# A change to a kernel

A Trainium2 kernel in Tile for eight cores. Each change is traced through the code before it is run; then its result is given, and at the end why.

## The inputs

From the reference program:

~~~python
D_MODEL = 1024
BATCH = 1
SEQ = 256
DEPTH = 2
RMS_EPS = 1e-6
MASK_VALUE = -1e30
LB_FLOOR = 1e-20
ATT_DK = 64
ATT_HEADS = D_MODEL // (2 * ATT_DK)
ATT_DV = 2 * ATT_DK
ATT_QK_WIDTH = ATT_HEADS * 2 * ATT_DK
ATT_V_WIDTH = ATT_HEADS * ATT_DV
ATT_BLOCK = 128
POOL_WINDOWS = (2, 4, 8, 16)
POOL_GROUPS = 4
POOL_WIDTH = D_MODEL
POOL_GW = POOL_WIDTH // POOL_GROUPS
HGRN_DK = 128
HGRN_DV = 128
HGRN_HEADS = D_MODEL // HGRN_DV
HGRN_K_WIDTH = HGRN_HEADS * HGRN_DK
HGRN_V_WIDTH = HGRN_HEADS * HGRN_DV
HGRN_CHUNK = 64
N_BRANCHES = 3
IN_SIZES = (ATT_QK_WIDTH, ATT_QK_WIDTH, ATT_V_WIDTH, POOL_WIDTH,
            HGRN_K_WIDTH, HGRN_K_WIDTH, HGRN_V_WIDTH, HGRN_V_WIDTH, N_BRANCHES * D_MODEL)
IN_COLS = sum(IN_SIZES)
PEER_HEADS = 8
PEER_DQ = 256
PEER_DHALF = PEER_DQ // 2
PEER_NKEYS = 128
PEER_NEXPERTS = PEER_NKEYS * PEER_NKEYS
PEER_TOPK = 16
PEER_TOKEN_BLOCK = 128
kernel_name = "hybrid_diffattn_pool_hgrn2_peer_adaln"
_drawn_inputs = setup_float32
def setup_float32(seed: int = 0) -> dict:
    key = jax.random.key(0)
    ks = jax.random.split(key, 19)
    D = D_MODEL
    def nrm(k, shape, scale):
        return jax.random.normal(k, shape, jnp.float32) * scale
    return {
        "x": nrm(ks[0], (BATCH, SEQ, D), 1.0),
        "c": nrm(ks[1], (BATCH, D), 1.0),
        "ada_w": nrm(ks[2], (DEPTH, D, 6 * D), 0.5 * D ** -0.5),
        "ada_b": nrm(ks[3], (DEPTH, 6 * D), 0.02),
        "norm_mix_g": 1.0 + nrm(ks[4], (DEPTH, D), 0.05),
        "w_in": nrm(ks[5], (DEPTH, D, IN_COLS), D ** -0.5),
        "diff_lambda": nrm(ks[6], (DEPTH, 4, ATT_DK), 0.1),
        "diff_subln_g": 1.0 + nrm(ks[7], (DEPTH, ATT_DV), 0.05),
        "pool_w": nrm(ks[8], (DEPTH, POOL_GROUPS, POOL_GW, POOL_GW), POOL_GW ** -0.5),
        "pool_scale": 1.0 + nrm(ks[9], (DEPTH, POOL_WIDTH), 0.05),
        "hgrn_lower_bounds": 1.0 + nrm(ks[10], (DEPTH, HGRN_K_WIDTH), 0.1),
        "hgrn_norm_g": 1.0 + nrm(ks[11], (DEPTH, HGRN_DV), 0.05),
        "w_out": nrm(ks[12], (DEPTH, D, D), D ** -0.5),
        "norm_ffn_g": 1.0 + nrm(ks[13], (DEPTH, D), 0.05),
        "peer_w_query": nrm(ks[14], (DEPTH, D, PEER_HEADS * PEER_DQ), D ** -0.5),
        "peer_sub_keys": nrm(ks[15], (DEPTH, 2, PEER_NKEYS, PEER_DHALF), PEER_DHALF ** -0.5),
        "peer_u": nrm(ks[16], (DEPTH, PEER_NEXPERTS, D), D ** -0.5),
        "peer_v": nrm(ks[17], (DEPTH, PEER_NEXPERTS, D), 1.0),
        "final_g": 1.0 + nrm(ks[18], (D,), 0.05),
    }
def setup_float32(seed=0):
    import zlib
    import numpy as np
    out = dict(_drawn_inputs(seed))
    spreads = {}
    factors = {'hgrn_lower_bounds': 26.098}
    for name, (base, spread) in spreads.items():
        noise = np.random.default_rng([zlib.crc32(name.encode()), seed]).standard_normal(out[name].shape)
        drawn = base * np.exp(spread * noise) if base else spread * noise
        out[name] = __import__('jax').numpy.asarray(drawn.astype(out[name].dtype))
    for name, factor in factors.items():
        out[name] = (out[name] * factor).astype(out[name].dtype)
    return out
def setup_inputs():
    return {k: jnp.asarray(v).astype(jnp.bfloat16) for k, v in setup_float32(0).items()}
~~~

## The kernel

This version passes the check below. Parts that the changes do not touch are left out, as marked.

~~~python
import math
import numpy as np
import ml_dtypes
import concourse.bass as bass
from concourse import mybir
ALL = ("core_a", "core_b", "hbm")
RG = [list(range(8))]
F32 = mybir.dt.float32
BF = mybir.dt.bfloat16
U32 = mybir.dt.uint32
AF = mybir.ActivationFunctionType
OP = mybir.AluOpType
AX = mybir.AxisListType
NLAYER = 2
EPS = 1e-6
LN_SHIFT = 32
LN_OFF = LN_SHIFT * math.log(2.0)
def input_shard_spec():
    return {
        "ada_w": (None, None, ALL),
        "ada_b": (None, ALL),
        "pool_w": (None, ("core_a", "core_b"), None, "hbm"),
        "pool_scale": (None, ALL),
        "hgrn_lower_bounds": (None, ALL),
        "w_out": (None, None, ALL),
        "peer_w_query": (None, None, ALL),
        "peer_u": (None, ALL, None),
        "peer_v": (None, ALL, None),
    }
# ... lines 30 to 56 left out
def kernel(tc, ins, outs):
    nc = tc.nc
    V, S, G, T, D = nc.vector, nc.scalar, nc.gpsimd, nc.tensor, nc.sync
# ... lines 60 to 68 left out
    t_iota = nc.inline_tensor(np.tile(np.arange(128, dtype=np.float32), (128, 1)).astype(bfn), name="t_iota")
    t_iota16 = nc.inline_tensor(np.tile(np.arange(16, dtype=np.float32), (128, 1)), name="t_iota16")
    from contextlib import ExitStack
    with ExitStack() as es:
        cst = es.enter_context(tc.tile_pool(name="cst", bufs=1))
        wp = es.enter_context(tc.tile_pool(name="wp", bufs=1))
        w2 = es.enter_context(tc.tile_pool(name="w2", bufs=2))
        up = es.enter_context(tc.tile_pool(name="up", bufs=4))
        ap_ = es.enter_context(tc.tile_pool(name="act", bufs=1))
        sm = es.enter_context(tc.tile_pool(name="sm", bufs=1))
        pp = es.enter_context(tc.tile_pool(name="ps", bufs=5, space=bass.MemoryType.PSUM))
        ptp = es.enter_context(tc.tile_pool(name="pt", bufs=1, space=bass.MemoryType.PSUM))
        pup = es.enter_context(tc.tile_pool(name="pu", bufs=2, space=bass.MemoryType.PSUM))
        def ps(shape=(128, 512)):
            return pp.tile([128, 512], F32, name="ps", tag="ps")
        def pt():
            return ptp.tile([128, 1024], BF, name="pt", tag="pt")
        def pu():
            return pup.tile([128, 1024], BF, name="pu", tag="pu")
        def pua():
            return pup.tile([128, 512], F32, name="pua", tag="pu")
        def gather(dst, src, **kw):
            with tc.collective(replica_groups=RG, shared_outs=[dst], sems=1) as cc:
                (r,) = cc.sems
                cc.remote_dma_broadcast_einops(dst, src, remote_sem=r, **kw)
                cc.wait_inc(r, 16, acquire=[dst])
        SYNC = mybir.DependencyInfo(mybir.DependencyClass.Sync, mybir.DependencyReason.DATA)
        NOSYNC = mybir.DependencyInfo(mybir.DependencyClass.NoSync, mybir.DependencyReason.DATA)
        def after(inst, other, info=SYNC):
            tc.add_manual_dep(inst.ins, other.ins.name, info, reason="order")
        es.enter_context(tc.manual_schedule(engines={mybir.EngineType.SP}))
        R_C, R_MG, R_FG, R_FIN, R_AB, R_PS, R_LB, R_HG, R_SG = 0, 8, 24, 40, 48, 60, 62, 64, 66
        NR = 68
        eyeb = cst.tile([128, 128], BF, name="eyeb")
        rows = cst.tile([128, 128], BF, name="rows")
        V.memset(rows[:], 0.0)
        S.dma_start(out=rows[R_C:R_C + 8, :], in_=ins["c"][:, :].rearrange("o (c p) -> (o c) p", p=128))
        S.dma_start(out=eyeb[:], in_=t_eyeb[:, :])
        S.dma_start(out=rows[R_AB:R_AB + 12, :], in_=ins["ada_b"][:, :].rearrange("l (c p) -> (l c) p", p=128))
        S.dma_start(out=rows[R_MG:R_MG + 16, :], in_=ins["norm_mix_g"][:, :].rearrange("l (c p) -> (l c) p", p=128))
        xt = ap_.tile([128, 2, 1024], BF, name="xt", tag="mga")
        S.dma_start(out=xt[:], in_=ins["x"][0].rearrange("(a p) d -> p a d", p=128))
# ... lines 111 to 116 left out
        adw = wp.tile([128, NLAYER, 8, 768], BF, name="adw", tag="v")
        def load_ada(l, gate=None):
            d = D.dma_start(out=adw[:, l], in_=ins["ada_w"][l].rearrange("(c p) n -> p c n", p=128))
            if gate is not None:
                after(d, gate)
        load_ada(0)
        pid = nc.sync.partition_id()
        xo = cst.tile([128, 2, 128], BF, name="xo")
        D.dma_start(out=xo[:], in_=ins["x"][0, :, bass.ds(pid * 128, 128)].rearrange("(a p) d -> p a d", p=128))
        pm = cst.tile([128, 8], F32, name="pm")
        D.dma_start(out=pm[:], in_=t_pm[bass.ds(pid, 1)].rearrange("o p f -> (o p) f"))
        WIN = [("hf", 5120), ("hq", 4096), ("aq", 0), ("ak", 1024), ("hg", 7168),
               ("z0", 8192), ("z1", 9216), ("z2", 10240), ("av", 2048), ("pp", 3072), ("pp2", 0), ("hi", 6144)]
        def load_wz(l, wz, lo, hi, gate=None):
            for i in (0, 1, 2, 3, 8, 9, 11, 4, 5, 6, 7)[lo:hi]:
                nm, off = WIN[i]
                n = 256 if nm == "pp" else 128
                o = (pid // 2) * 256 + off if nm == "pp" else pid * 128 + off
                d = D.dma_start(out=wz[:, :, i * 128:i * 128 + n],
                                in_=ins["w_in"][l, :, bass.ds(o, n)].rearrange("(c p) n -> p c n", p=128))
                if gate is not None:
                    after(d, gate)
                    gate = None
        def load_mix_small(l, w):
            w["pw"] = w2.tile([128, 2, 128], BF, name="pw", tag="pw")
            D.dma_start(out=w["pw"][:], in_=ins["pool_w"][l, 0].rearrange("(c p) n -> p c n", p=128))
            w["wo"] = w2.tile([128, 8, 128], BF, name="wo", tag="wo")
            D.dma_start(out=w["wo"][:], in_=ins["w_out"][l].rearrange("(c p) n -> p c n", p=128))
        def load_q():
            wq = ap_.tile([128, NLAYER, 8, 256], BF, name="wq", tag="ge")
            for l in range(NLAYER):
                W[l]["wq"] = wq[:, l]
                D.dma_start(out=wq[:, l], in_=ins["peer_w_query"][l].rearrange("(c p) n -> p c n", p=128))
                W[l]["sk"] = w2.tile([128, 2, 128], BF, name="sk", tag="sk")
                D.dma_start(out=W[l]["sk"][:], in_=ins["peer_sub_keys"][l].rearrange("h k d -> k h d"))
        def load_u(l, w, gate=None):
            w["us"] = wp.tile([128, 16, 1024], BF, name=f"u{l}", tag="u")
            for e in range(0, 16, 2):
                d = D.dma_start(out=w["us"][:, e:e + 2, :], in_=ins["peer_u"][l, e * 128:(e + 2) * 128, :].rearrange("(a b) d -> b a d", b=128))
                if gate is not None:
                    after(d, gate)
                    gate = None
        def load_v(l, w, lo, hi, gate=None):
            if lo == 0:
                w["v"] = wp.tile([128, 16, 1024], BF, name=f"v{l}", tag="v")
            for e in range(2 * lo, 2 * hi, 2):
                d = D.dma_start(out=w["v"][:, e:e + 2, :], in_=ins["peer_v"][l, e * 128:(e + 2) * 128, :].rearrange("(a b) d -> b a d", b=128))
                if gate is not None:
                    after(d, gate)
                    gate = None
        W = [dict(), dict()]
        W[0]["wz"] = wp.tile([128, 8, 1536], BF, name="wz0", tag="wz")
        load_wz(0, W[0]["wz"], 0, 2)
        load_q()
        ones32 = cst.tile([128, 128], F32, name="ones32")
        V.memset(ones32[:], 1.0)
        onesm = cst.tile([128, 128], BF, name="onesm")
        V.memset(onesm[:], 1.0 / 128)
        ones1 = cst.tile([128, 1], BF, name="ones1")
        V.memset(ones1[:], 1.0)
        one32 = cst.tile([128, 1], F32, name="one32")
        V.memset(one32[:], 1.0)
        e1 = cst.tile([128, 16], F32, name="e1")
        V.memset(e1[:], math.e)
        epst = cst.tile([128, 1], F32, name="epst")
        V.memset(epst[:], EPS)
        lnoff = cst.tile([128, 256], F32, name="lnoff")
# ... lines 184 to 187 left out
        cols = cst.tile([128, NR], F32, name="cols")
        V.tensor_copy(cols[:], ptr[:, 0:NR])
        ce = cst.tile([128, 8], F32, name="ce")
# ... lines 191 to 193 left out
        cact = cst.tile([128, 8], BF, name="cact")
        V.tensor_tensor(cact[:], ce[:], cols[:, R_C:R_C + 8], OP.mult)
        adao = cst.tile([128, NLAYER, 6], F32, name="adao")
        adall = cst.tile([128, NLAYER, 48], F32, name="adall")
        ad1 = cst.tile([128, NLAYER, 2, 8], F32, name="ad1")
        own = cst.tile([128, NLAYER, 4], F32, name="own")
        def ada_mm(l, gate=None):
            pa = pua() if gate else ps()
            for i in range(6):
                for k in range(8):
                    m_ = T.matmul(pa[:, i:i + 1], lhsT=adw[:, l, k, i * 128:(i + 1) * 128], rhs=cact[:, k:k + 1], start=(k == 0), stop=(k == 7))
                    if gate is not None and i + k == 0:
                        after(m_, gate, NOSYNC)
            return V.tensor_tensor(adao[:, l, :], pa[:, 0:6], cols[:, R_AB + 6 * l:R_AB + 6 * l + 6], OP.add)
        def ada_gather(l):
            gat = cst.tile([128, 8, 6], F32, name=f"adgat{l}")
            gather(gat[:], adao[:, l, :], repeat="R p f -> S p R f")
            return gat
        def ada_post(l, gat):
            V.tensor_copy(adall[:, l, :], gat[:].rearrange("p r f -> p (r f)"))
            for n, (scb, rg) in enumerate(((8, R_MG), (32, R_FG))):
                V.scalar_tensor_tensor(ad1[:, l, n, :], adall[:, l, scb:scb + 8], 1.0, cols[:, rg + 8 * l:rg + 8 * l + 8], OP.add, OP.mult)
            tmp = cst.tile([128, 4, 8], F32, name=f"owt{l}")
            for i, src in enumerate((ad1[:, l, 0, :], ad1[:, l, 1, :], adall[:, l, 16:24], adall[:, l, 40:48])):
                V.tensor_tensor(tmp[:, i, :], src, pm[:], OP.mult)
            V.tensor_reduce(own[:, l, :], tmp[:], AX.X, OP.add)
# ... lines 220 to 222 left out
        bias_t = cst.tile([128, 384], F32, name="bias_t")
        D.dma_start(out=bias_t[:], in_=t_bias[bass.ds(pid, 1)].rearrange("o p f -> (o p) f"))
        band = cst.tile([128, 2, 256], BF, name="band")
        D.dma_start(out=band[:], in_=t_band[bass.ds(pid, 1)].rearrange("o p (a f) -> (o p) a f", a=2))
        masks = cst.tile([128, 8, 128], BF, name="masks")
        D.dma_start(out=masks[:], in_=t_masks[:, :, :])
        lamt = sm.tile([128, NLAYER, 2, 2, 64], BF, name="lamt", tag="lg", bufs=2)
        D.dma_start(out=lamt[:], in_=ins["diff_lambda"][:, :, :].rearrange("l (a b) d -> l a b d", a=2).unsqueeze(0).broadcast_to([128, NLAYER, 2, 2, 64]))
        eye32 = cst.tile([128, 128], F32, name="eye32")
        D.dma_start(out=eye32[:], in_=t_eye[:, :])
        iota = cst.tile([128, 128], BF, name="iota")
        D.dma_start(out=iota[:], in_=t_iota[:, :])
        iota16 = cst.tile([128, 16], F32, name="iota16")
        D.dma_start(out=iota16[:], in_=t_iota16[:, :])
        fin = cst.tile([128, 1], F32, name="fin")
        fint = cst.tile([128, 8], F32, name="fint")
        V.tensor_tensor(fint[:], cols[:, R_FIN:R_FIN + 8], pm[:], OP.mult)
        V.tensor_reduce(fin[:], fint[:], AX.X, OP.add)
        lamp = sm.tile([128, NLAYER, 2, 64], F32, name="lamp", tag="lg", bufs=2)
        V.tensor_tensor(lamp[:], lamt[:, :, :, 0, :], lamt[:, :, :, 1, :], OP.mult)
        lams = cst.tile([128, NLAYER, 2], F32, name="lams")
        V.tensor_reduce(lams[:], lamp[:], AX.X, OP.add)
        S.activation(lams[:], lams[:], AF.Exp)
        nlam = cst.tile([128, NLAYER], F32, name="nlam")
        sgain = cst.tile([128, NLAYER], F32, name="sgain")
# ... lines 248 to 251 left out
        lbv = cst.tile([128, NLAYER], F32, name="lbv")
        lbm = cst.tile([128, NLAYER], F32, name="lbm")
        lb1 = cst.tile([128, NLAYER], F32, name="lb1")
        lmx = cst.tile([128, 1], F32, name="lmx")
        V.tensor_reduce(lmx[:], cols[:, R_LB:R_LB + 2], AX.X, OP.max, negate=True)
        lbe = cst.tile([128, 2], F32, name="lbe")
        lbs = cst.tile([128, 1], F32, name="lbs")
# ... lines 259 to 264 left out
        xj = sm.tile([128, 256], F32, name="xj", tag="xj", bufs=2)
# ... lines 266 to 269 left out
        st = {}
        def norm_first():
            hT = ap_.tile([128, 8, 256], BF, name="hT", tag="hT")
            for a in range(2):
                ss = sm.tile([128, 1], F32, name="ss", tag="ss")
                sq = ap_.tile([128, 1024], BF, name="sqx", tag="gr")
                S.activation(sq[:], xt[:, a, :], AF.Square, accum_out=ss[:])
                S.activation(ss[:], ss[:], AF.Ln, scale=1.0 / 1024, bias=epst[:, 0:1])
                S.activation(ss[:], ss[:], AF.Exp, scale=-0.5)
                xn = ap_.tile([128, 1024], BF, name="xn", tag="gs")
                V.tensor_scalar(xn[:], xt[:, a, :], ss[:, 0:1], None, OP.mult)
                p = pu()
                for c in range(8):
                    T.transpose(p[:, c * 128:(c + 1) * 128], xn[:, c * 128:(c + 1) * 128], eyeb[:])
                for c in range(8):
                    if (c + a) % 2:
                        st["h0"] = S.activation(hT[:, c, a * 128:(a + 1) * 128], p[:, c * 128:(c + 1) * 128], AF.Identity,
                                     scale=ad1[:, 0, 0, c:c + 1], bias=adall[:, 0, c:c + 1])
                    else:
                        V.tensor_scalar(hT[:, c, a * 128:(a + 1) * 128], p[:, c * 128:(c + 1) * 128],
                                        ad1[:, 0, 0, c:c + 1], adall[:, 0, c:c + 1], OP.mult, OP.add)
            return hT
        def ssq_cols(sq, dst):
            p = ps()
            for a in range(2):
                T.matmul(p[:, a:a + 1], lhsT=sq[:, a * 128:(a + 1) * 128], rhs=ones1[:], start=True, stop=True)
            V.tensor_copy(dst[:, 0:2], p[:, 0:2])
            V.tensor_tensor(dst[:, 2:4], p[:, 0:2], dst[:, 0:2], OP.subtract)
        def rstd_tok(q4, gelu=False):
            rt = sm.tile([128, 2], F32, name="rt", tag="rt")
            V.tensor_reduce(rt[:], q4.rearrange("p r (h a) -> p a r h", h=2), AX.XY, OP.add)
            ln = S.activation(rt[:], rt[:], AF.Ln, scale=1.0 / 1024, bias=epst[:, 0:1])
            if "gelu" in st:
                pl = S.preload_act_table_set("natural_log_exp_and_others")
                after(pl, st.pop("gelu"), NOSYNC)
                after(ln, pl, NOSYNC)
            st["rt"] = S.activation(rt[:], rt[:], AF.Exp, scale=-0.5)
            if gelu:
                pl = S.preload_act_table_set("gelu_and_others")
                after(pl, st["rt"], NOSYNC)
                st["gl"] = pl
            return rt
        def norm_exchange(x, l, n, w=None):
            msg = sm.tile([128, 260], BF, name="msg", tag="msg")
            sq = sm.tile([128, 256], BF, name="sq", tag="sq")
            S.activation(sq[:], x[:], AF.Square)
            V.tensor_scalar(msg[:, 0:256], x[:], own[:, l, n:n + 1], None, OP.mult)
            ssq_cols(sq, msg[:, 256:260])
            rec = ap_.tile([128, 8, 260], BF, name="rec", tag="gs")
            gather(rec[:], msg[:], repeat="R p f -> S p R f")
            if n == 1:
                msl = sm.tile([128, 256], BF, name="msl", tag="msl")
                V.scalar_tensor_tensor(msl[:], x[:], own[:, l, n:n + 1], msg[:, 0:256], OP.mult, OP.subtract)
                rlo = ap_.tile([128, 8, 256], BF, name="rlo", tag="gr")
                gather(rlo[:], msl[:], repeat="R p f -> S p R f")
                if l == 0:
                    st["gat"] = ada_gather(1)
            pq = []
            def scores(a):
                pq.append(ps())
                i = 0
                for lhs, wi in ((rec, 0), (rec, 1), (rlo, 0)):
                    for k in range(8):
                        st["sc"] = T.matmul(pq[a][:, 0:256], lhsT=lhs[:, k, a * 128:(a + 1) * 128], rhs=w["ws"][:, wi, k, :], start=(i == 0), stop=(i == 23))
                        i += 1
            if n == 1:
                scores(0)
            rt = rstd_tok(rec[:, :, 256:260], gelu=(n == 1))
            pr = ps()
            for a in range(2):
                dg = sm.tile([128, 128], F32, name="dg", tag="dg", bufs=2)
                V.tensor_scalar(dg[:], eye32[:], rt[:, a:a + 1], None, OP.mult)
                T.matmul(pr[:, a * 128:(a + 1) * 128], lhsT=ones32[:], rhs=dg[:], start=True, stop=True)
            rb = sm.tile([128, 256], F32, name="rb", tag="rb")
            V.tensor_copy(rb[:], pr[:, 0:256])
            if n == 1:
                scores(1)
                pq.append(rt)
            if n == 0:
                return rec, rb, rt
            hT = ap_.tile([128, 8, 256], BF, name="hT", tag="hT")
            shb = 24
            for c in range(8):
                ht = sm.tile([128, 256], F32, name="ht", tag="ht", bufs=4)
                (V if c < 2 else G).tensor_tensor(ht[:], rec[:, c, 0:256], rb[:], OP.mult)
                S.activation(hT[:, c, :], ht[:], AF.Identity, bias=adall[:, l, shb + c:shb + c + 1])
            return hT, pq, rb
        def head_norm(po, gain, gate, name):
            sq = sm.tile([128, 256], BF, name="hsq", tag="hsq", bufs=2)
            S.activation(sq[:], po[:, 0:256], AF.Square)
            p2 = ps()
            T.matmul(p2[:, 0:256], lhsT=onesm[:], rhs=sq[:], start=True, stop=True)
            r = sm.tile([128, 256], F32, name="hr", tag="hr", bufs=2)
            S.activation(r[:], p2[:, 0:256], AF.Ln, bias=epst[:, 0:1])
            S.activation(r[:], r[:], AF.Exp, scale=-0.5)
            gr = sm.tile([128, 256], F32, name="hgr", tag="hgr", bufs=2)
            V.tensor_tensor(gr[:], r[:], gate, OP.mult)
            o = sm.tile([128, 256], F32, name=name, tag=name)
            V.scalar_tensor_tensor(o[:], po[:, 0:256], gain, gr[:], OP.mult, OP.mult)
            return o
        def mixer(l, hT, w, rb, rt):
            wz = w["wz"]
            def zT(i, dst):
                for k in range(8):
                    st["z"] = T.matmul(dst, lhsT=wz[:, k, i * 128:(i + 1) * 128], rhs=hT[:, k, 0:256], start=(k == 0), stop=(k == 7))
            def scaled(dst, src):
                V.tensor_tensor(dst.rearrange("p (a b) -> p a b", a=2), src[:].rearrange("p (a b) -> p a b", a=2),
                                rb[:].unsqueeze(1).broadcast_to([128, 2, 256]), OP.mult)
# ... lines 378 to 380 left out
            zc = ap_.tile([128, 512], F32, name="zc", tag="q2a")
            if rb is None:
                V.tensor_scalar(zc[:], pfq[:], -44.0, None, OP.max)
            else:
                scaled(zc[:], pfq)
                for i in range(2):
                    V.tensor_scalar(zc[:, i * 256:(i + 1) * 256], zc[:, i * 256:(i + 1) * 256], w["shc"][:, i:i + 1], -44.0, OP.add, OP.max)
            ee = ap_.tile([128, 512], F32, name="ee", tag="q2b" if rb is None else "hT")
            rr = ap_.tile([128, 512], F32, name="rr", tag="q2c")
            for h in range(2):
# ... lines 391 to 394 left out
                if h == 0:
                    ff = ap_.tile([128, 256], F32, name="ff", tag="ff")
                    V.tensor_scalar(ff[:], rr[:, 0:256], lb1[:, l:l + 1], lbm[:, l:l + 1], OP.mult, OP.add)
                    S.activation(ff[:], ff[:], AF.Ln, scale=float(2.0 ** LN_SHIFT))
                    bc = ap_.tile([128, 256], F32, name="bc", tag="bc")
                    V.tensor_tensor_scan(bc[:], ff[:], lnoff[:], 0.0, OP.add, OP.subtract)
            kk = ap_.tile([128, 256], BF, name="kk", tag="kk")
            V.scalar_tensor_tensor(kk[:], ee[:, 0:256], lb1[:, l:l + 1], rr[:, 0:256], OP.mult, OP.mult)
            qq = ap_.tile([128, 256], BF, name="qq", tag="qq")
            G.tensor_tensor(qq[:], zc[:, 256:512], rr[:, 256:512], OP.mult)
            X = ap_.tile([128, 8, 256], BF, name="X", tag="gr")
            for li, B in enumerate((256, 128, 64, 32, 16, 8, 4, 2)):
                h = B // 2
                nb = 256 // B
                dd = sm.tile([128, 256], F32, name="dd", tag="dd", bufs=2)
                b3 = bc[:].rearrange("p (n b) -> p n b", b=B)
                d3 = dd[:].rearrange("p (n b) -> p n b", b=B)
                mid = b3[:, :, h - 1:h].broadcast_to([128, nb, h])
                eng = G if li in (2, 5) else V
                eng.tensor_tensor(d3[:, :, 0:h], mid, b3[:, :, 0:h], OP.subtract)
                eng.tensor_tensor(d3[:, :, h:B], b3[:, :, h:B], mid, OP.subtract)
                ed = sm.tile([128, 256], BF, name="ed", tag="ed", bufs=2)
                S.activation(ed[:], dd[:], AF.Exp)
                for hh, src in ((0, kk), (1, qq)):
                    eng2 = V if hh == 0 else G
                    sl = slice(hh * h, hh * h + h)
                    eng2.tensor_tensor(X[:, li, :].rearrange("p (n b) -> p n b", b=B)[:, :, sl],
# ... lines 422 to 426 left out
            qm = ap_.tile([128, 2, 256], BF, name="qm", tag="qm")
            G.memset(qm[:], 0.0)
            km = ap_.tile([128, 256], BF, name="km", tag="km")
            if rb is None:
                S.copy(qm[0:64, 0, :], pqk[0:64, 0:256])
                S.copy(qm[64:128, 1, :], pqk[64:128, 0:256])
                V.tensor_copy(km[:], pqk[:, 256:512])
            else:
                zs = sm.tile([128, 512], F32, name="zs", tag="lg", bufs=2)
# ... lines 436 to 439 left out
            zv = ap_.tile([128, 2, 512], BF, name="zv", tag="zv")
            for a in range(2):
                pv = ps()
                for k in range(8):
                    zm = T.matmul(pv[:], lhsT=hT[:, k, a * 128:(a + 1) * 128], rhs=wz[:, k, 1024:1536], start=(k == 0), stop=(k == 7))
                if rb is None:
                    S.copy(zv[:, a, :], pv[:])
                else:
                    V.scalar_tensor_tensor(zv[:, a, :], pv[:], rt[:, a:a + 1], w["shv"][:], OP.mult, OP.add)
            aT = ap_.tile([128, 3, 128], BF, name="aT", tag="aT")
            pa = pt()
            for qt in range(2):
                n = 128 * (qt + 1)
                psc = ps()
                for m in range(2):
                    T.matmul(psc[:, m * n:(m + 1) * n], lhsT=qm[:, m, qt * 128:(qt + 1) * 128], rhs=km[:, 0:n], start=True, stop=True)
                lg = sm.tile([128, 2, 256], F32, name="lg", tag="lg", bufs=2)
                V.scalar_tensor_tensor(lg[:, :, 0:n], psc[:, 0:2 * n].rearrange("p (m n) -> p m n", m=2), 0.125,
                                       bias_t[:, (0 if qt == 0 else 128):(128 if qt == 0 else 384)].unsqueeze(1).broadcast_to([128, 2, n]), OP.mult, OP.add)
                mx = sm.tile([128, 2], F32, name="mx", tag="mx", bufs=2)
                V.tensor_reduce(mx[:], lg[:, :, 0:n], AX.X, OP.max, negate=True)
                sme = sm.tile([128, 2], F32, name="sme", tag="sme", bufs=2)
                for m in range(2):
# ... lines 463 to 465 left out
                aa = sm.tile([128, 256], BF, name="aa", tag="aa", bufs=2)
                V.tensor_scalar(lg[:, 1, 0:n], lg[:, 1, 0:n], sme[:, 1:2], None, OP.mult)
                V.scalar_tensor_tensor(aa[:, 0:n], lg[:, 0, 0:n], sme[:, 0:1], lg[:, 1, 0:n], OP.mult, OP.add)
                for kt in range(qt + 1):
                    j = qt + kt
                    T.transpose(pa[:, j * 128:(j + 1) * 128], aa[:, kt * 128:(kt + 1) * 128], eyeb[:])
            S.copy(aT[:].rearrange("p a b -> p (a b)"), pa[:, 0:384])
            sig = ap_.tile([128, 4, 256], F32, name="sig", tag="ge")
            gz = ap_.tile([128, 4, 256], F32, name="gz", tag="gz")
            for half in range(2):
# ... lines 476 to 478 left out
                gv = gz[:, 2 * half:2 * half + 2, :].rearrange("p a b -> p (a b)")
                if rb is None:
                    V.tensor_scalar(gv, pg[:], -44.0, None, OP.max)
                else:
                    scaled(gv, pg)
                    for i in range(2 * half, 2 * half + 2):
# ... lines 485 to 490 left out
                S.activation(sl2, sl2, AF.Exp, scale=-1.0)
            hgs = ap_.tile([128, 256], F32, name="hgs", tag="hgs")
            G.tensor_tensor(hgs[:], gz[:, 0, :], sig[:, 0, :], OP.mult)
            g2r = ap_.tile([128, 256], F32, name="g2r", tag="g2r")
            G.tensor_tensor(g2r[:], hgs[:], sig[:, 3, :], OP.mult)
            if l == 0:
                peer_prep(0, W[0], st["z"])
                ada_mm(1, st["z"])
                peer_prep(1, W[1])
            aM = ap_.tile([128, 2, 8, 128], BF, name="aM", tag="gs")
            for a in range(2):
                ts = slice(a * 128, (a + 1) * 128)
                for hf in range(2):
                    pm_ = ps()
                    for j in range(4):
                        li = hf * 4 + j
                        if li < 7:
                            T.matmul(pm_[:, j * 128:(j + 1) * 128], lhsT=X[:, li + 1, ts], rhs=X[:, li + 1, ts], start=True, stop=True)
                        else:
                            T.matmul(pm_[:, j * 128:(j + 1) * 128], lhsT=kk[:, ts], rhs=qq[:, ts], start=True, stop=True)
                    V.tensor_tensor(aM[:, a, hf * 4:hf * 4 + 4, :], pm_[:].rearrange("p (a b) -> p a b", a=4), masks[:, hf * 4:hf * 4 + 4, :], OP.mult)
            px = ps()
            T.matmul(px[:, 0:128], lhsT=X[:, 0, 0:128], rhs=X[:, 0, 128:256], start=True, stop=True)
            aX = ap_.tile([128, 128], BF, name="aX", tag="aX")
            V.tensor_copy(aX[:], px[:, 0:128])
            pr = ps()
            for a in range(2):
                o_ = pr[:, a * 128:(a + 1) * 128]
                if a == 1:
                    T.matmul(o_, lhsT=zv[:, 0, 384:512], rhs=aX[:], start=True, stop=False)
                for li in range(8):
                    T.matmul(o_, lhsT=zv[:, a, 384:512], rhs=aM[:, a, li, :], start=(a == 0 and li == 0), stop=(li == 7))
            po = ps()
            T.matmul(po[:, 0:128], lhsT=zv[:, 0, 0:128], rhs=aT[:, 0, :], start=True, stop=True)
            T.matmul(po[:, 128:256], lhsT=zv[:, 0, 0:128], rhs=aT[:, 1, :], start=True, stop=False)
            T.matmul(po[:, 128:256], lhsT=zv[:, 1, 0:128], rhs=aT[:, 2, :], start=False, stop=True)
            ppd = ps()
            for cc in range(2):
                for a in range(2):
                    T.matmul(ppd[:, cc * 256:(cc + 1) * 256], lhsT=zv[:, a, 128 + cc * 128:256 + cc * 128], rhs=band[:, a, :], start=(a == 0), stop=(a == 1))
            pld = ap_.tile([128, 2, 256], BF, name="pld", tag="pld")
            S.copy(pld[:].rearrange("p a b -> p (a b)"), ppd[:])
            ppy = ps()
            for cc in range(2):
                T.matmul(ppy[:, 0:256], lhsT=w["pw"][:, cc, :], rhs=pld[:, cc, :], start=(cc == 0), stop=(cc == 1))
            oa = head_norm(po, sgain[:, l:l + 1], sig[:, 1, :], "oa")
            op_ = sm.tile([128, 256], F32, name="op_", tag="op_")
            V.scalar_tensor_tensor(op_[:], ppy[:, 0:256], cols[:, R_PS + l:R_PS + l + 1], sig[:, 2, :], OP.mult, OP.mult)
            G.tensor_tensor(oa[:], oa[:], op_[:], OP.add)
            orr = head_norm(pr, cols[:, R_HG + l:R_HG + l + 1], g2r[:], "orr")
            mg = ap_.tile([128, 256], BF, name="mg", tag="mg")
            st["mg"] = V.tensor_tensor(mg[:], oa[:], orr[:], OP.add)
            mga = ap_.tile([128, 8, 256], BF, name="mga", tag="mga")
            gather(mga[:], mg[:], repeat="R p f -> S p R f")
            py = ps()
            for k in range(8):
                st["py"] = T.matmul(py[:, 0:256], lhsT=w["wo"][:, k, :], rhs=mga[:, k, :], start=(k == 0), stop=(k == 7))
            score_shift(l, w)
            return py
        def sh_parts(l, off):
            shh = sm.tile([128, 2, 8], BF, name="shh", tag="shh", bufs=2)
            V.tensor_copy(shh[:, 0, :], adall[:, l, off:off + 8])
            V.tensor_tensor(shh[:, 1, :], adall[:, l, off:off + 8], shh[:, 0, :], OP.subtract)
            return shh
        def shift_z(l, w, g1, g2):
            shh = sh_parts(l, 0)
            p = pua()
            for k in range(8):
                mm_ = T.matmul(p[0:2, :], lhsT=shh[:, :, k], rhs=w["wz"][:, k, 1024:1536], start=(k == 0), stop=(k == 7))
                if k == 0:
                    after(mm_, g1, NOSYNC)
            shs = sm.tile([2, 512], F32, name="shvs", tag="shvs")
            S.copy(shs[:], p[0:2, :])
            p = pua()
            for i in range(8):
                for k in range(8):
                    mm_ = T.matmul(p[:, 2 * i:2 * i + 2], lhsT=w["wz"][:, k, i * 128:(i + 1) * 128], rhs=shh[:, :, k], start=(k == 0), stop=(k == 7))
                    if i + k == 0:
                        after(mm_, g2, NOSYNC)
            w["shc"] = cst.tile([128, 8], F32, name="shc")
            V.tensor_reduce(w["shc"][:], p[:, 0:16].rearrange("p (a b) -> p a b", b=2), AX.X, OP.add)
            p = pua()
            T.matmul(p[:], lhsT=ones32[0:2, :], rhs=shs[:], start=True, stop=True)
            w["shv"] = ap_.tile([128, 512], F32, name="shv", tag="q2b")
            S.copy(w["shv"][:], p[:])
        def peer_prep(l, w, gate=None):
            pk = pu()
            for h in range(2):
                tr = T.transpose(pk[:, h * 128:(h + 1) * 128], w["sk"][:, h, :], eyeb[:])
                if gate is not None and h == 0:
                    after(tr, gate, NOSYNC)
            skT = ap_.tile([128, 2, 128], BF, name="skT", tag="skT")
            S.copy(skT[:].rearrange("p a b -> p (a b)"), pk[:, 0:256])
            wqT = ap_.tile([128, 2, 8, 128], BF, name="wqT", tag=("mga", "gs")[l])
            for h in range(2):
                p = pu()
                for k in range(8):
                    T.transpose(p[:, k * 128:(k + 1) * 128], w["wq"][:, k, h * 128:(h + 1) * 128], eyeb[:])
                (S.copy if h else V.tensor_copy)(wqT[:, h].rearrange("p a b -> p (a b)"), p[:])
            ws = w["ws"] = ap_.tile([128, 2, 8, 256], BF, name="ws", tag="ws", bufs=2)
            for k2 in range(4):
                p = pua()
                for j in range(2):
                    for h in range(2):
                        last = T.matmul(p[:, j * 256 + h * 128:j * 256 + (h + 1) * 128], lhsT=wqT[:, h, k2 * 2 + j, :], rhs=skT[:, h, :], start=True, stop=True)
                hi, lo = (ws[:, i, 2 * k2:2 * k2 + 2, :].rearrange("p a b -> p (a b)") for i in range(2))
                S.copy(hi, p[:])
                V.tensor_tensor(lo, p[:], hi, OP.subtract)
            return last
        def score_shift(l, w):
            shh = sh_parts(l, 24)
            p = pua()
            for i in range(16):
                m_ = T.matmul(p[0:2, 0:256], lhsT=shh[:, :, i % 8], rhs=w["ws"][:, i // 8, i % 8, :], start=(i == 0), stop=(i == 15))
                if i == 0:
                    after(m_, st["py"], NOSYNC)
            shs = sm.tile([2, 256], F32, name="shs", tag="shs")
            S.copy(shs[:], p[0:2, 0:256])
            T.matmul(p[:, 256:512], lhsT=ones32[0:2, :], rhs=shs[:], start=True, stop=True)
            w["shs"] = sm.tile([128, 256], F32, name="shsb", tag="shsb")
            S.copy(w["shs"][:], p[:, 256:512])
        def peer(l, hT, pq, rb, w, x1):
            sc = ap_.tile([128, 4, 128], F32, name="sc", tag="q2a")
# ... lines 614 to 616 left out
            for a in range(16):
                p = pu()
                for c in range(8):
                    tr = T.transpose(p[:, c * 128:(c + 1) * 128], us[:, a, c * 128:(c + 1) * 128], eyeb[:])
                    if c == 0 and a > 5:
                        after(tr, st["py"] if a < 12 else st["sc"], NOSYNC)
                (S.copy if a % 2 or a > 11 else V.tensor_copy)(us[:, a, :], p[:])
            ge = ap_.tile([128, 16, 256], BF, name="ge", tag="ge")
            def uact(lo, hi, bank, gate=None):
                for a2 in range(lo, hi):
                    pa = bank()
                    for j in range(2):
                        a = a2 * 2 + j
                        for k in range(8):
                            um = T.matmul(pa[:, j * 256:(j + 1) * 256], lhsT=us[:, a, k * 128:(k + 1) * 128], rhs=hT[:, k, :], start=(k == 0), stop=(k == 7))
                            if k == 0:
                                after(um, st["sc"], NOSYNC)
                    gl = S.activation(ge[:, a2 * 2:a2 * 2 + 2, :].rearrange("p a t -> p (a t)"), pa[:], AF.Gelu)
                    if gate is not None:
                        after(gl, gate, NOSYNC)
                return um, gl
            uact(0, 5, ps)
            def top16(src, vals, idxs, n):
                s2 = sm.tile([128, 128], F32, name="s2", tag="s2", bufs=2)
                V.max(vals[:, 0:8], src)
                V.match_replace(s2[:, 0:n], vals[:, 0:8], src, -3e38)
                V.max(vals[:, 8:16], s2[:, 0:n])
                V.max_index(idxs[:, 0:8], vals[:, 0:8], src)
                return V.max_index(idxs[:, 8:16], vals[:, 8:16], s2[:, 0:n])
            def route(a):
                val = sm.tile([128, 2, 16], F32, name="val", tag="val", bufs=2)
                idx = sm.tile([128, 2, 16], U32, name="idx", tag="idx", bufs=2)
                top = sm.tile([128, 16], F32, name="top", tag="top", bufs=2)
                pos = sm.tile([128, 16], U32, name="pos", tag="pos", bufs=2)
                pck = sm.tile([128, 3, 16], BF, name="pck", tag="pck", bufs=2)
                for h in range(2):
                    top16(sc[:, a * 2 + h, :], val[:, h, :], idx[:, h, :], 128)
                cand = sm.tile([128, 112], F32, name="cand", tag="cand", bufs=2)
                cd = V.tensor_tensor(cand[:, 0:64].rearrange("p (i j) -> p i j", j=16), val[:, 0, 0:4].unsqueeze(2).broadcast_to([128, 4, 16]),
                                val[:, 1, :].unsqueeze(1).broadcast_to([128, 4, 16]), OP.add)
                if a == 1:
                    after(cd, st["ol"], NOSYNC)
                V.tensor_tensor(cand[:, 64:112].rearrange("p (i j) -> p i j", j=4), val[:, 0, 4:16].unsqueeze(2).broadcast_to([128, 12, 4]),
                                val[:, 1, 0:4].unsqueeze(1).broadcast_to([128, 12, 4]), OP.add)
                idf = sm.tile([128, 2, 16], BF, name="idf", tag="idf", bufs=2)
                V.tensor_copy(idf[:], idx[:])
                top16(cand[:], top[:], pos[:], 112)
                p4 = sm.tile([128, 2, 16], U32, name="p4", tag="p4", bufs=2)
                V.tensor_scalar(p4[:, 0, :], pos[:], 4, None, OP.logical_shift_right)
                V.tensor_scalar(p4[:, 1, :], pos[:], 2, None, OP.logical_shift_right)
                ij = sm.tile([128, 2, 16], F32, name="ij", tag="ij", bufs=2)
                V.scalar_tensor_tensor(ij[:, 0, :], p4[:, 1, :], -12.0, p4[:, 0, :], OP.add, OP.max)
                mm = sm.tile([128, 16], F32, name="mm", tag="mm", bufs=2)
# ... lines 670 to 672 left out
                nm = sm.tile([128, 1], F32, name="nm", tag="nm", bufs=2)
                V.tensor_scalar(nm[:], top[:, 0:1], -0.5, None, OP.mult)
                th = sm.tile([128, 16], F32, name="th", tag="th", bufs=2)
                st["th"] = S.activation(th[:], top[:], AF.Tanh, scale=0.5, bias=nm[:, 0:1])
                dn = sm.tile([128, 16], F32, name="dn", tag="dn", bufs=2)
                V.tensor_scalar(dn[:], th[:], -1.0, 1.0, OP.mult, OP.add)
                V.reciprocal(dn[:], dn[:])
                es_ = sm.tile([128, 1], F32, name="es_", tag="es_", bufs=2)
# ... lines 681 to 683 left out
                eq = sm.tile([128, 2, 16, 16], BF, name="eq", tag="dd", bufs=2)
# ... lines 685 to 692 left out
                pks = sm.tile([16, 3, 128], BF, name="pks", tag="pks", bufs=2)
                V.tensor_copy(pks[:].rearrange("p a b -> p (a b)"), ptk[0:16, 0:384])
                rk = sm.tile([128, 3, 16], BF, name="rk", tag="rk", bufs=2)
                gather(rk[:], pks[:], rearrange="R k f (S t) -> S (R k) f t")
                return rk
            def rows_hot(a, rk):
                ahl = sm.tile([128, 3, 16], U32, name="ahl", tag="ahl", bufs=2)
# ... lines 700 to 704 left out
                oh = sm.tile([128, 16, 16], BF, name="oh", tag="oh", bufs=2)
                ol = sm.tile([128, 16, 8], BF, name="ol", tag="ol", bufs=2)
# ... lines 707 to 709 left out
                if a == 0:
                    oha = ap_.tile([128, 4, 4, 128], BF, name="oha", tag="gs")
                    tl = [oha[:, i] for i in range(4)]
                else:
                    tl = [sm.tile([128, 4, 128], BF, name="ohA", tag=("hr", "dd")[i % 2], bufs=2)[:] for i in range(4)]
# ... lines 715 to 720 left out
            def gates(a, rk, tl):
                gs = ap_.tile([128, 128, 16], BF, name=f"gs{a}", tag=("gz", "gs")[a])
                for t4 in range(4):
                    tt = slice(t4 * 4, t4 * 4 + 4)
                    pg = ps()
                    ohB = sm.tile([128, 4, 128], BF, name="ohB", tag="hgr", bufs=2)
                    hb = V.tensor_tensor(ohB[:], iota[:].unsqueeze(1).broadcast_to([128, 4, 128]), rk[:, 1, tt].unsqueeze(2).broadcast_to([128, 4, 128]), OP.is_equal)
                    if a == 0:
                        after(hb, st["pck"], NOSYNC)
                    for j in range(4):
                        T.matmul(pg[:, j * 128:(j + 1) * 128], lhsT=ohB[:, j, :], rhs=tl[t4][:, j, :], start=True, stop=True)
                    S.copy(gs[:, :, tt].rearrange("p a t -> p t a"), pg[:].rearrange("p (t a) -> p t a", t=4))
                gr = ap_.tile([128, 8, 16, 16], BF, name=f"gr{a}", tag=("gr", "mga")[a])
                gather(gr[:].rearrange("p r a t -> p r (a t)"), gs[:].rearrange("p (s a) t -> p s (a t)", s=8), rearrange="R p S f -> S p R f")
                return gr
            with tc.high_priority():
                rk0 = route(0)
# ... lines 738 to 743 left out
            xn = sm.tile([128, 256], F32, name="xj", tag="xj", bufs=2)
            for a in range(2):
                for a4 in range(4):
                    s = slice(a4 * 4, a4 * 4 + 4)
                    wm = V.tensor_tensor(ge[:, s, a * 128:(a + 1) * 128].rearrange("p a (r t) -> p a r t", r=8),
                                         ge[:, s, a * 128:(a + 1) * 128].rearrange("p a (r t) -> p a r t", r=8),
                                         grs[a][:, :, s, :].rearrange("p r a t -> p a r t"), OP.mult)
            if l + 1 < NLAYER:
                ada_post(1, st["gat"])
                load_wz(l + 1, W[l + 1]["wz"], 5, 12, gate=wm)
                load_mix_small(l + 1, W[l + 1])
            pors = []
            for a in range(2):
                ts = slice(a * 128, (a + 1) * 128)
                pv = [ps(), ps()]
                for e in range(16):
                    for hf in range(2):
                        vm = T.matmul(pv[hf][:], lhsT=ge[:, e, ts], rhs=w["v"][:, e, hf * 512:(hf + 1) * 512], start=(e == 0), stop=(e == 15))
                po = sm.tile([128, 8, 128], BF, name="po", tag="lg", bufs=2)
                st["gelu"] = S.copy(po[:, 0:4, :].rearrange("p a b -> p (a b)"), pv[0][:])
                after(V.tensor_copy(po[:, 4:8, :].rearrange("p a b -> p (a b)"), pv[1][:]), wm, NOSYNC)
                por = ap_.tile([128, 8, 128], BF, name="por", tag=("q2b", "q2c")[a])
                gather(por[:], po[:], rearrange="R p S f -> S p R f")
                pors.append(por)
            for a in range(2):
                ts = slice(a * 128, (a + 1) * 128)
                psu = ps()
                for r in range(8):
                    pm = T.matmul(psu[:, 0:128], lhsT=pors[a][:, r, :], rhs=eyeb[:], start=(r == 0), stop=(r == 7))
                    if r == 0:
                        after(pm, vm, NOSYNC)
                V.scalar_tensor_tensor(xn[:, ts], psu[:, 0:128], own[:, l, 3:4], x1[:, ts], OP.mult, OP.add)
            st["psu"] = pm
            st["vm"] = vm
            return xn
        load_ada(1)
        load_u(0, W[0])
        for l in range(NLAYER):
            if l == 0:
                hT = norm_first()
            else:
                shift_z(l, W[l], st["vm"], st["psu"])
                hT, rbz, rtz = norm_exchange(xj, l, 0)
                load_u(l, W[l], st["rt"])
                load_v(l, W[l], 0, 8)
            py = mixer(l, hT, W[l], *((None, None) if l == 0 else (rbz, rtz)))
            x1 = sm.tile([128, 256], F32, name="x1", tag="x1")
            st["x1"] = V.scalar_tensor_tensor(x1[:], py[:, 0:256], own[:, l, 2:3], xj[:], OP.mult, OP.add)
            hT2, pq, rb2 = norm_exchange(x1, l, 1, W[l])
            if l + 1 < NLAYER:
                W[l + 1]["wz"] = wp.tile([128, 8, 1536], BF, name="wz1", tag="wz")
                load_v(l, W[l], 0, 8, st["rt"])
            xj = peer(l, hT2, pq, rb2, W[l], x1)
        msg = sm.tile([128, 260], BF, name="msgf", tag="msg")
        xs = sm.tile([128, 256], F32, name="xs", tag="xs")
        V.tensor_scalar(xs[:], xj[:], fin[:, 0:1], None, OP.mult)
        pf = ps()
        for a in range(2):
            T.transpose(pf[:, a * 128:(a + 1) * 128], xs[:, a * 128:(a + 1) * 128], eye32[:])
        S.copy(msg[:, 0:256], pf[:, 0:256])
        sq = sm.tile([128, 256], BF, name="sq", tag="sq")
        S.activation(sq[:], xj[:], AF.Square)
        ssq_cols(sq, msg[:, 256:260])
        rec = ap_.tile([128, 8, 260], BF, name="recf", tag="gs")
        gather(rec[:], msg[:, 0:260], repeat="R p f -> S p R f")
        rt = rstd_tok(rec[:, :, 256:260])
        ob = ap_.tile([128, 2, 8, 128], BF, name="ob", tag="mga")
        for a in range(2):
            if a == 0:
                V.tensor_scalar(ob[:, a], rec[:, :, a * 128:(a + 1) * 128], rt[:, a:a + 1], None, OP.mult)
            else:
                S.activation(ob[:, a], rec[:, :, a * 128:(a + 1) * 128], AF.Copy, scale=rt[:, a:a + 1])
            D.dma_start(out=outs[0][0, a * 128:(a + 1) * 128, :], in_=ob[:, a].rearrange("p r d -> p (r d)"))
~~~

## The check

Each version is built for the chip and then run in the instruction-level simulator with its race detector on. The run must end, and the outputs must be finite and agree with the reference within bounds. A version can fail by a data race, a semaphore race, a deadlock, NaN or inf, wrong values, a read of memory that it has not written, or a refusal by the build. The simulator fills memory that was never written with NaN and refuses most reads of bytes that still belong to an earlier tile. Tile gives a tile its slot at its first write; tiles of one tag take their slots in the order in which the code first writes them, while other ready work may be reordered; a deadlock over slots is found when the kernel is built.

## Change 1, to the kernel above

~~~diff
--- before.py
+++ after.py
@@ -143,7 +143,7 @@
             w["wo"] = w2.tile([128, 8, 128], BF, name="wo", tag="wo")
             D.dma_start(out=w["wo"][:], in_=ins["w_out"][l].rearrange("(c p) n -> p c n", p=128))
         def load_q():
-            wq = ap_.tile([128, NLAYER, 8, 256], BF, name="wq", tag="ge")
+            wq = wp.tile([128, 16, 1024], BF, name="wq", tag="u")[:, 0:4, :].rearrange("p a b -> p (a b)").rearrange("p (l c n) -> p l c n", l=NLAYER, c=8)
             for l in range(NLAYER):
                 W[l]["wq"] = wq[:, l]
                 D.dma_start(out=wq[:, l], in_=ins["peer_w_query"][l].rearrange("(c p) n -> p c n", p=128))
@@ -350,7 +350,7 @@
             hT = ap_.tile([128, 8, 256], BF, name="hT", tag="hT")
             shb = 24
             for c in range(8):
-                ht = sm.tile([128, 256], F32, name="ht", tag="ht", bufs=4)
+                ht = sm.tile([128, 256], F32, name="ht", tag=("hgr", "hr")[c % 2], bufs=2)
                 (V if c < 2 else G).tensor_tensor(ht[:], rec[:, c, 0:256], rb[:], OP.mult)
                 S.activation(hT[:, c, :], ht[:], AF.Identity, bias=adall[:, l, shb + c:shb + c + 1])
             return hT, pq, rb
@@ -358,7 +358,7 @@
             sq = sm.tile([128, 256], BF, name="hsq", tag="hsq", bufs=2)
             S.activation(sq[:], po[:, 0:256], AF.Square)
             p2 = ps()
-            T.matmul(p2[:, 0:256], lhsT=onesm[:], rhs=sq[:], start=True, stop=True)
+            st["p2"] = T.matmul(p2[:, 0:256], lhsT=onesm[:], rhs=sq[:], start=True, stop=True)
             r = sm.tile([128, 256], F32, name="hr", tag="hr", bufs=2)
             S.activation(r[:], p2[:, 0:256], AF.Ln, bias=epst[:, 0:1])
             S.activation(r[:], r[:], AF.Exp, scale=-0.5)
@@ -494,9 +494,9 @@
             g2r = ap_.tile([128, 256], F32, name="g2r", tag="g2r")
             G.tensor_tensor(g2r[:], hgs[:], sig[:, 3, :], OP.mult)
             if l == 0:
-                peer_prep(0, W[0], st["z"])
+                prep_turn(0, W[0], st["z"])
+                prep_turn(1, W[1], st["z"])
                 ada_mm(1, st["z"])
-                peer_prep(1, W[1])
             aM = ap_.tile([128, 2, 8, 128], BF, name="aM", tag="gs")
             for a in range(2):
                 ts = slice(a * 128, (a + 1) * 128)
@@ -540,6 +540,8 @@
             orr = head_norm(pr, cols[:, R_HG + l:R_HG + l + 1], g2r[:], "orr")
             mg = ap_.tile([128, 256], BF, name="mg", tag="mg")
             st["mg"] = V.tensor_tensor(mg[:], oa[:], orr[:], OP.add)
+            if l == 0:
+                prep_scores(0, w, st["p2"])
             mga = ap_.tile([128, 8, 256], BF, name="mga", tag="mga")
             gather(mga[:], mg[:], repeat="R p f -> S p R f")
             py = ps()
@@ -573,30 +575,32 @@
             T.matmul(p[:], lhsT=ones32[0:2, :], rhs=shs[:], start=True, stop=True)
             w["shv"] = ap_.tile([128, 512], F32, name="shv", tag="q2b")
             S.copy(w["shv"][:], p[:])
-        def peer_prep(l, w, gate=None):
+        def prep_turn(l, w, gate):
             pk = pu()
             for h in range(2):
                 tr = T.transpose(pk[:, h * 128:(h + 1) * 128], w["sk"][:, h, :], eyeb[:])
-                if gate is not None and h == 0:
+                if h == 0:
                     after(tr, gate, NOSYNC)
-            skT = ap_.tile([128, 2, 128], BF, name="skT", tag="skT")
-            S.copy(skT[:].rearrange("p a b -> p (a b)"), pk[:, 0:256])
-            wqT = ap_.tile([128, 2, 8, 128], BF, name="wqT", tag=("mga", "gs")[l])
+            w["skT"] = ap_.tile([128, 2, 128], BF, name="skT", tag=f"skT{l}")
+            S.copy(w["skT"][:].rearrange("p a b -> p (a b)"), pk[:, 0:256])
+            w["wqT"] = ap_.tile([128, 2, 8, 128], BF, name="wqT", tag=f"wqT{l}")
             for h in range(2):
                 p = pu()
                 for k in range(8):
                     T.transpose(p[:, k * 128:(k + 1) * 128], w["wq"][:, k, h * 128:(h + 1) * 128], eyeb[:])
-                (S.copy if h else V.tensor_copy)(wqT[:, h].rearrange("p a b -> p (a b)"), p[:])
-            ws = w["ws"] = ap_.tile([128, 2, 8, 256], BF, name="ws", tag="ws", bufs=2)
+                (S.copy if h else V.tensor_copy)(w["wqT"][:, h].rearrange("p a b -> p (a b)"), p[:])
+        def prep_scores(l, w, gate):
+            ws = w["ws"] = ap_.tile([128, 2, 8, 256], BF, name="ws", tag="ws")
             for k2 in range(4):
                 p = pua()
                 for j in range(2):
                     for h in range(2):
-                        last = T.matmul(p[:, j * 256 + h * 128:j * 256 + (h + 1) * 128], lhsT=wqT[:, h, k2 * 2 + j, :], rhs=skT[:, h, :], start=True, stop=True)
+                        m_ = T.matmul(p[:, j * 256 + h * 128:j * 256 + (h + 1) * 128], lhsT=w["wqT"][:, h, k2 * 2 + j, :], rhs=w["skT"][:, h, :], start=True, stop=True)
+                        if j + h == 0:
+                            after(m_, gate, NOSYNC)
                 hi, lo = (ws[:, i, 2 * k2:2 * k2 + 2, :].rearrange("p a b -> p (a b)") for i in range(2))
                 S.copy(hi, p[:])
                 V.tensor_tensor(lo, p[:], hi, OP.subtract)
-            return last
         def score_shift(l, w):
             shh = sh_parts(l, 24)
             p = pua()
@@ -782,6 +786,7 @@
             if l == 0:
                 hT = norm_first()
             else:
+                prep_scores(l, W[l], st["vm"])
                 shift_z(l, W[l], st["vm"], st["psu"])
                 hT, rbz, rtz = norm_exchange(xj, l, 0)
                 load_u(l, W[l], st["rt"])
~~~

### Trace

1. Hunks in order.
- `load_q`: wq leaves `ap_` tag "ge" for `wp` tag "u" (one slot), as a view of a [128,16,1024] tile.
- `norm_exchange`: ht leaves tag "ht" (4 slots) for "hgr"/"hr" (2 slots each).
- `head_norm`: the ones-matmul handle is kept as `st["p2"]`.
- `mixer`: two `prep_turn` calls, then `ada_mm(1)`; `prep_scores(0)` follows mg.
- `peer_prep` is split in two. skT and wqT get tags per layer, and ws has one slot.
- Main loop: `prep_scores(1)` runs before `shift_z`, gated on `st["vm"]`.

2. The wq view. `[:, 0:4, :]` has 4·1024 = 4096 contiguous elements per partition, and (l c n) is 2·8·256 = 4096. `wq[:, l]` is [128,8,256], which matches the rearranged `peer_w_query[l]`. l=0 fills elements 0..2047 and l=1 fills 2048..4095. Transposes read `w["wq"][:, k, h*128:(h+1)*128]` for k=0..7, h=0..1: the last one ends at 7·256+256 = 2048 of that layer. Everything read was loaded. The other 12 rows of the tile are never read under this name.

3. Does `load_u(0, W[0])` overwrite wq before it is read? In code order wq's first write is in `load_q`, u0's is in `load_u(0)` before the loop, and wq's readers are traced later, in `mixer(0)`. u0 gets a slot only at its first write, and "u" has one. The release of wq depends on all its accessors, including the later-traced transposes. So u0's first DMA waits for the loads of wq and all 32 wq transposes. The overwrite is closed by that release, which leaves the question of a cycle.

4. Can SP, held in code order by `manual_schedule`, block something those transposes need? The blocked instruction is the first u0 DMA. Ahead of it on SP stand adw(0), xo, pm, the first wz loads, wq and sk of both layers, bias_t, band, masks, lamt, eye32, iota, iota16 and `load_ada(1)`. The remaining wz0 load calls are not printed. Nothing stands between `load_ada(1)`, `load_u(0, W[0])` and the loop. The z matmuls read the full wz0. The printed SP loads inside the loop are v0, u1, v1 and layer 1's weights, none of them an input of z.
   The transposes need wq, sk, eyeb (a ScalarE DMA), "pu" slots, and a place on PE after `st["z"]`. z needs hT from `norm_first` (xt, by ScalarE DMA, and adall of layer 0) and "ps" banks that V or S empties with the early constants. No printed link goes through u0, v0 or a later gather. The SP wait ends at the transposes; no cycle appears.

5. "pu" slots. There are two. First-write order in layer 0 from here: pk, p, p (turn 0); pk, p, p (turn 1); `pa` of `ada_mm(1)`; four pua of `prep_scores(0)`; one of `score_shift`; then the 16 us transposes.
   First trip: pk of turn 0 follows `norm_first`'s two tiles, which the hT copies empty. Middle: turn 1's pk waits for a tile of turn 0 to be copied into wqT. Last: `ada_mm` waits for a copy of turn 1. Each of these is emptied by `S.copy` or `V.tensor_copy` into wqT0, wqT1, skT0 or skT1, each a fresh slot.
   Does `ada_mm(1)` need adw(1) behind the blocked u0? `load_ada(1)` is called one line earlier, so it is ahead on SP. The us transposes, which need u0, follow all of these in the tag, so they cannot hold a slot that frees u0. Closed.

6. Gates. `st["z"]` is set by every `zT`; the handle passed is the newest before `prep_turn`. `st["p2"]` is overwritten by the second `head_norm`, for orr, traced before `prep_scores(0)`. `st["vm"]` is set at the end of `peer(0)`, before the loop reaches l=1. All three are PE matmuls and the gated instructions are PE too, so NOSYNC only fixes queue order between traced-earlier and traced-later instructions. Data order comes from Tile's tracking. No gate points forward.

7. Sources of `prep_scores`. `w["wqT"]` and `w["skT"]` are set by `prep_turn` for both layers, called under `l == 0`. For l=1 their tags have no other user in the printed code, so the bytes survive until layer 1. A trip k2=3, j=1, h=1 reads `wqT[:, 1, 7, :]` and writes columns 384:512 of the 512-wide bank. The four start/stop groups use disjoint columns and none accumulates afterwards. The Trainium skill's PSUM page says a starting matmul clears bits, not data, so earlier columns stay intact. The `tensor_tensor` for lo has one PSUM input, p, and one SBUF input, hi; legal, since that page allows one tensor input from PSUM.

8. ws with one slot. ws0 is written in `prep_scores(0)` before `score_shift(0)` and both `scores` calls read it. ws1's first write is the `S.copy(hi, p[:])` after vm. It waits for ws0's readers: the `tensor_tensor` for lo in `prep_scores(0)`, score_shift(0), scores(0), scores(1). Those lie before `peer(0)`'s gelu and value matmuls by data, so none waits on ws1. ws1 is complete before `score_shift(1)` and layer 1's scores by tracked reads. `shift_z`'s pua follow in the same tag, and each earlier one is emptied by S and V into ws1. Closed.

9. Could prep_scores(1) hang with the psu matmuls? `psu` uses "ps" banks and the por gathers; prep uses "pu" and resident SBUF. Neither waits on the other except shift_z's own gate on psu. Closed.

10. ht in shared tags. hgr order per layer: gr (oa), gr (orr), ht c=0,2,4,6, then ohB. hr order: r, r, ht c=1,3,5,7, then ohA for a=1. Each slot is 256·4 = 1024 bytes; ohB and ohA are 4·128·2 = 1024.
    Trip c=0 takes a slot after head_norm's final use; c=4 waits for the Identity activation of c=0 or its slot's last owner; c=6 waits likewise. The activation needs only ht, adall and hT's slot, whose earlier readers are z matmuls (or, in layer 1, ee's users). Does any ht wait on ohB or ohA of the same layer? ht needs rec and rb, neither from routing, and precedes them in tag order. In layer 1, gr and r wait for layer 0's gate matmuls, long upstream. rows_hot and gates are partly left out, but the tag users there are printed. Closed.

11. Tags that lost users. "mga" now runs xt, then mga; "gs" runs xn, xn, aM; "ge" runs sig, ge. Each later tile waits for the former's readers. Removing wqT removes waits only together with its bytes. sig no longer waits for the wq transposes, and its slot has no earlier tile, so no read is exposed.

12. Space: wqT0 and wqT1 add 8192 bytes, the second skT 512; ws returns 8192 and ht 4096. Net −3584 bytes per partition. "u" stays at 32 KiB, and "ge" stays at 8192 because of the ge tile.

13. Weighing. The arithmetic of ws, hT and the shifts is unchanged. The riskiest access is u0's DMA into the slot wq held, traced before wq's readers. It is closed by slot-at-first-write with a release on all accessors, and by SP holding `load_ada(1)` before `load_u(0, W[0])`. What remains is unprinted SP loads of wz0, with no printed sign that they come after u0. The forecast is a pass.

Verdict before the run: it passes the check (chance of passing: 86 in 100).

### Result

The version passed the check.

## Why change 1 passed

A near version was refused by the build:

~~~text
ValueError: Not enough space for pool "sm" with 35.28125 kb per partition, max_allocated=0 in MemoryType.SB. There was 33.59375 kb per partition left
Pool allocated at kernel.py:88
~~~

From that version to this one:

~~~diff
--- before.py
+++ after.py
@@ -591,5 +591,5 @@
                 (S.copy if h else V.tensor_copy)(w["wqT"][:, h].rearrange("p a b -> p (a b)"), p[:])
         def prep_scores(l, w, gate):
-            ws = w["ws"] = ap_.tile([128, 2, 8, 256], BF, name="ws", tag="ws", bufs=2)
+            ws = w["ws"] = ap_.tile([128, 2, 8, 256], BF, name="ws", tag="ws")
             for k2 in range(4):
                 p = pua()
~~~

The easiest place to break was SBUF space. Keeping `w["wqT"]` and `w["skT"]` for both layers takes 4096 + 512 bytes per layer. Before, only one 512-byte skT slot was charged, since both wqT tiles shared the tags "mga" and "gs". The growth is 8192 + 512 = 8704 bytes per partition. `ws` is 2·8·256·2 = 8192 bytes per slot, and ht's own four slots gave back 4096.

The line that pays for it is `ws = w["ws"] = ap_.tile([128, 2, 8, 256], BF, name="ws", tag="ws")`. The near version differs only by `bufs=2` there. Its net growth is 8704 − 4096 = 4608 bytes, and the message shows pool "sm" needing 35.28125 KiB with 33.59375 left, 1.6875 KiB short. Dropping the second slot leaves 41.59375 KiB, so 6.3125 KiB is spare. The message gives the rule: the pool's full size must fit in what the earlier pools leave.

One slot is safe because `prep_scores(l, W[l], st["vm"])` now stands at the head of layer 1. By then every reader of layer 0's ws, in `prep_scores`, `score_shift` and `scores`, has been written in the code and none depends on the new ws, so the wait for the slot can end.

On a chip. No chip run of this version is shown, and a pass in the simulator leaves that open.

The trace in hindsight. The forecast was right. Step 12 decides it: its sum recounts to 8192 + 512 − 8192 − 4096 = −3584, and the near run's shortage fits the same figures with one more 8192-byte slot. Step 8 gives why one ws slot is enough, but its "by data" is false for the gelu matmuls: they read us and hT, and `after(um, st["sc"], NOSYNC)` is what puts them behind the scores. That none of ws0's readers waits on ws1 still holds. Step 13 names u0's DMA as the riskiest access; the near run shows the tight place was space.

Step 10 says that `gates` is partly left out; it is printed whole, and only `rows_hot` has lines left out, whose tags cannot be checked.

Step 11 is too broad in one phrase and short in two lists. "its slot has no earlier tile" holds in layer 0 only; in layer 1 the slot last held layer 0's ge. "runs xt, then mga" omits gr1 and ob, which use the same tag, and the "gs" list omits rec, oha, gs1 and recf.

Step 4 left the unprinted wz0 loads open; the pass settles that the build found no deadlock.

To carry over. When a change keeps per-layer buffers alive longer, add up slot bytes times slots for each altered tag across the pools. If a tag drops to one slot, check that no reader of the first tile depends on its second writer or on work held behind that writer.
